# A change to a kernel

A Trainium2 kernel in raw Bass. Each change is traced through the code before it is run; then its result is given, and at the end why.

## The inputs

From the reference program:

~~~python
D_MODEL = 2048
BATCH = 1
SEQ = 256
DEPTH = 2
CHUNK = 64
N_MIXERS = 2
N_LAYERS_A = (DEPTH + 1) // 2
N_LAYERS_B = DEPTH // 2
HEAD_DIM = 64
N_Q_HEADS = D_MODEL // HEAD_DIM
N_KV_HEADS = max(4, N_Q_HEADS // 8)
GQA_GROUP = N_Q_HEADS // N_KV_HEADS
WINDOW = 128
WIN_CHUNKS = WINDOW // CHUNK
QKV_WIDTH = (N_Q_HEADS + 2 * N_KV_HEADS) * HEAD_DIM
SGU_CHUNK = 128
SGU_WIDTH = D_MODEL
SGU_GROUPS = 16
SGU_GROUP_DIM = SGU_WIDTH // SGU_GROUPS
D_FF = -(-8 * D_MODEL // (3 * 256)) * 256
N_MOD = 6
EPS = 1e-6
NEG_INF = -1e30
kernel_name = "hybrid_swa_sink_gmlp_adaln_trunk"
_drawn_inputs = setup_inputs
def setup_inputs(seed: int = 0) -> dict:
    key = jax.random.key(seed)
    ks = jax.random.split(key, 20)
    f32 = jnp.float32
    D = D_MODEL
    T = SGU_CHUNK
    nrm = lambda k, shape, s: jax.random.normal(k, shape, f32) * s
    return {
        "x": nrm(ks[0], (BATCH, SEQ, D), 1.0),
        "c": nrm(ks[1], (BATCH, D), 1.0),
        "w_ada": nrm(ks[2], (DEPTH, D, N_MOD * D), 0.5 * D ** -0.5),
        "b_ada": nrm(ks[3], (DEPTH, N_MOD * D), 0.02),
        "attn_w_qkv": nrm(ks[4], (N_LAYERS_A, D, QKV_WIDTH), D ** -0.5),
        "attn_q_gain": 1.0 + nrm(ks[5], (N_LAYERS_A, HEAD_DIM), 0.05),
        "attn_k_gain": 1.0 + nrm(ks[6], (N_LAYERS_A, HEAD_DIM), 0.05),
        "attn_sinks": nrm(ks[7], (N_LAYERS_A, N_Q_HEADS), 0.5),
        "attn_w_o": nrm(ks[8], (N_LAYERS_A, N_Q_HEADS * HEAD_DIM, D), (N_Q_HEADS * HEAD_DIM) ** -0.5),
        "sgu_w_in": nrm(ks[9], (N_LAYERS_B, D, 2 * SGU_WIDTH), D ** -0.5),
        "sgu_v_gain": 1.0 + nrm(ks[10], (N_LAYERS_B, SGU_WIDTH), 0.05),
        "sgu_w_s": nrm(ks[11], (N_LAYERS_B, SGU_GROUPS, T, T), T ** -0.5),
        "sgu_b_s": 1.0 + nrm(ks[12], (N_LAYERS_B, SGU_GROUPS, T), 0.05),
        "sgu_w_out": nrm(ks[13], (N_LAYERS_B, SGU_WIDTH, D), SGU_WIDTH ** -0.5),
        "ffn_w_gate": nrm(ks[14], (DEPTH, D, D_FF), D ** -0.5),
        "ffn_w_up": nrm(ks[15], (DEPTH, D, D_FF), D ** -0.5),
        "ffn_w_down": nrm(ks[16], (DEPTH, D_FF, D), D_FF ** -0.5),
    }
def setup_inputs(seed=0):
    import zlib
    import numpy as np
    out = dict(_drawn_inputs(seed))
    spreads = {}
    factors = {'attn_q_gain': 8.0,
     'attn_k_gain': 8.0,
     'attn_sinks': 8.0,
     'sgu_v_gain': 6.197,
     'sgu_b_s': 5.385}
    for name, (base, spread) in spreads.items():
        noise = np.random.default_rng([zlib.crc32(name.encode()), seed]).standard_normal(out[name].shape)
        drawn = base * np.exp(spread * noise) if base else spread * noise
        out[name] = __import__('jax').numpy.asarray(drawn.astype(out[name].dtype))
    for name, factor in factors.items():
        out[name] = (out[name] * factor).astype(out[name].dtype)
    return out
~~~

## The kernel

This version passes the check below. Parts that the changes do not touch are left out, as marked.

~~~python
from contextlib import ExitStack
import numpy as np
import concourse.bass as bass
from concourse import mybir
from concourse.alu_op_type import AluOpType as ALU
F32 = mybir.dt.float32
F32R = mybir.dt.float32r
ACT = mybir.ActivationFunctionType
AX = mybir.AxisListType
P = 128
D = 2048
S = 256
DT = D // P
FF = 5632
HEAD = 64
HEADS = D // HEAD
KV_HEADS = 4
PAIRS = HEADS // 2
NWIN = S // HEAD
GROUPS = 16
EPS = 1e-6
NMOD = 6
SH1, SC1, G1, SH2, SC2, G2 = range(NMOD)
RING = 8
KC = 2
NB = 512
BT = NB // P
SPLIT = 4
KI = DT // KC
AHEAD = 4
ADA_BLOCKS = NMOD * D // NB
ADA_PER_VECTOR = D // NB
MOD_COLS = NMOD * D // P
PHASES = [4, 4, 3]
QKV_BLOCKS = (HEADS + 2 * KV_HEADS) * HEAD // NB
OUT_BLOCKS = D // NB
def scores_after(j):
    group, t = divmod(j, PAIRS // KV_HEADS)
    return 8 * (group + 2) + 1 + 2 * t
SCORES_AT = {scores_after(j): j for j in range(PAIRS)}
# ... lines 41 to 46 stand in the diff
              [(QKV_BLOCKS + b, 2 * k + n) for b, k in OUT_ORDER for n in range(2)] +
              [(QKV_BLOCKS + b, k) for b in (2, 3) for k in range(KI)])
V_TURN_AT = {33 + 7 * k: k for k in range(4)}
MIX_AT = {35 + 7 * k: k for k in range(4)}
PARTED_BLOCKS = 5 * ADA_PER_VECTOR
PRO_ITEMS = 2 * ADA_PER_VECTOR * KI
def weave(units, steps, free=2):
    done = [min(steps, steps * (u + 1) // (units - free)) for u in range(units)]
    return [b - a for a, b in zip([0] + done, done)]
ATTN_RATES = [(4, 2), (21, 3.0), (56, 2.7), (70, 2.6), (72, 0)]
def weave_rates(rates, steps):
    per_unit = []
    for end, rate in rates:
        per_unit += [rate] * (end - len(per_unit))
    total, done, out = sum(per_unit), 0.0, []
# ... lines 62 to 67 left out
BODY_SUM_AFTER = 11
# ... lines 69 to 79 left out
class Stretch:
    def __init__(self, before, units, steps, block_units, repeat=1):
        self.units, self.steps, self.repeat, self.block_units = units, steps, repeat, block_units
        self.order = ring_order(steps)
        self.per_body = len(self.order)
        self.ada_items = sum(steps) // KC
        self.item0, self.unit0, self.block0, self.ada0 = before
        self.end = (self.item0 + self.per_body * repeat, self.unit0 + units * repeat,
                    self.block0 + units // block_units * repeat, self.ada0 + self.ada_items * repeat)
# ... lines 89 to 92 left out
    def sums_after(self):
        done, found = 0, {}
        for u, n in enumerate(self.steps):
            for _ in range(n):
                done += 1
                if done % DT == 0:
                    found[max(u - 2, 0)] = done // DT - 1
        return found
def plan():
    attn = Stretch((PRO_ITEMS, 0, 0, PRO_ITEMS), 72, ATTN_STEPS, 8)
    at = attn.end
    ffns = []
    for layer in range(2):
        if layer:
            sgu = Stretch(at, 96, weave(96, 128), 8)
            at = sgu.end
        phases = []
        for ph, blocks in enumerate(PHASES):
            woven = layer == 0 or ph == 0
            up = Stretch(at, 16, BODY_STEPS if woven else [0] * 16, 8, blocks)
            n = 8 * blocks
            down = Stretch(up.end, n, weave(n, ([32, 32, 16] if layer == 0 else [0] * 3)[ph], (2, 2, 8)[ph]), 2 * blocks)
            at = down.end
            phases.append((up, down))
        ffns.append(phases)
# ... lines 118 to 123 stand in the diff
NORM_BLOCKS = [0, 4, 7, 14]
V_BLOCKS = 10
HT = 2
HP = DT // HT
def trunk(nc, x_in, c_in, w_ada, b_ada, w_qkv, q_gain, k_gain, sinks, w_o, w_in, v_gain, w_s, b_s, w_out,
          w_gate, w_up, w_down, const_tiles, const_slopes, out):
    ctx = ExitStack()
    with ctx:
        def sb(name, shape, dt=F32):
            return ctx.enter_context(nc.sbuf_tensor(name, shape, dt))
        def sem(name):
            return ctx.enter_context(nc.semaphore(name))
        x = sb("x", [P, DT, S])
# ... lines 137 to 148 left out
        mod = sb("mod", [P, 2 * MOD_COLS])
        bias_t = sb("bias_t", [P, 2 * MOD_COLS])
# ... lines 151 to 154 left out
        epst = sb("epst", [P, 1])
# ... lines 156 to 158 left out
        qrstd, qroot, smax, den, inv = (small[:, a:b] for a, b in ((0, 16), (16, 32), (32, 36), (36, 40), (40, 44)))
# ... lines 160 to 180 left out
        qbd = area(0, PAIRS // KV_HEADS, NWIN, P)
        kdup = area(2048, KV_HEADS, S)
# ... lines 183 to 186 left out
        qsq = area(7168, BT, S)
        vpad = area(8192, 2, S + HEAD)
        kraw = area(8832, 2, S)
        ksq = area(9344, 2, S)
        abias = [area(9856 + P * i, P) for i in range(2)]
        krstd = area(10112, 512)
        vbuf = area(0, DT, S)
        bs_b = [area(4096, 4, P), area(10240, 4, P)]
        ugate, yf = xr
        ws_raw = [area(8704, 4, P), area(9216, 4, P)]
        ws_t = area(9728, 4, P)
        acc = ctx.enter_context(nc.psum_tensor("acc", [P, 2, BT, S], F32))
        aux = ctx.enter_context(nc.psum_tensor("aux", [P, 4, 512], F32))
        ADA_COLS = aux[:, 3, 0:2 * MOD_COLS]
# ... lines 201 to 207 stand in the diff
        loaded = [sem(f"loaded{s}") for s in range(RING)]
        kdup_loaded = sem("kdup_loaded")
        ws_loaded = [sem("ws_loaded0"), sem("ws_loaded1")]
        out_stored = [sem("out_stored0"), sem("out_stored1")]
        hi_made = sem("hi_made")
        lo_made = sem("lo_made")
        units_done = sem("units_done")
        ada_steps = sem("ada_steps")
        ada_summed = sem("ada_summed")
        mod_made = sem("mod_made")
        acc_read = [sem("acc_read0"), sem("acc_read1")]
        eps_made = sem("eps_made")
        c_made = sem("c_made")
# ... lines 221 to 232 left out
        parts_made = sem("parts_made")
        stat_summed = sem("stat_summed")
        root_made = sem("root_made")
        rstd_made = sem("rstd_made")
        xr_made = sem("xr_made")
        hf_made = sem("hf_made")
        h_hi_made = sem("h_hi_made")
        h_made = sem("h_made")
        att_cleared = sem("att_cleared")
        k_summed = sem("k_summed")
        k_root = sem("k_root")
        k_recip = sem("k_recip")
# ... lines 245 to 250 stand in the diff
        abias_made = sem("abias_made")
        scored = sem("scored")
        biased = sem("biased")
        max_made = sem("max_made")
        negmax_made = sem("negmax_made")
        exp_made = sem("exp_made")
        den_made = sem("den_made")
        inv_made = sem("inv_made")
        probs_made = sem("probs_made")
        p_turned = sem("p_turned")
        p_copied = sem("p_copied")
        o_summed = sem("o_summed")
# ... lines 263 to 275 left out
        def mod_col(layer, m, tile):
            return layer * MOD_COLS + m * DT + tile
# ... lines 278 to 284 left out
        def _(sp):
# ... lines 286 to 293 left out
            def send(slot, source, kind, number):
                if held[slot] is not None and held[slot][0] == "w":
                    sp.wait_ge(lo_made, held[slot][1] + 1)
                elif held[slot] is not None:
# ... lines 298 to 300 left out
            def send_body(st, unit_source, i=0):
                q0 = st.ada0 // KI
                for r, (kind, n) in enumerate(st.order):
                    slot = st.place(r)[0]
                    if kind == "w":
                        send(slot, unit_source(n, i), "w", st.unit0 + st.units * i + n)
                    else:
                        layer, b = divmod(q0 + n // KI, ADA_BLOCKS)
                        send(slot, columns(ada_v[layer][n % KI], b + i), "a", st.ada0 + st.ada_items * i + n)
            sp.wait_ge(rows_loaded, 16)
            for n in range(PRO_ITEMS):
                send(n % RING, columns(ada_v[0][n % KI], n // KI), "a", n)
# ... lines 313 to 317 left out
            def sgu_unit(n, i):
                b, k = divmod(n, KI)
# ... lines 320 to 322 left out
            def send_ffn(layer):
                for ph, (up, down) in enumerate(FFN[layer]):
                    def up_unit(n, i):
                        return columns((gate_v, up_v)[n // KI][layer][n % KI], PHASES[0] * ph + i)
# ... lines 327 to 331 left out
                    body_of = {"w": up.units, "a": up.ada_items}
# ... lines 333 to 337 left out
            send_body(ATTN, attn_unit)
# ... lines 339 to 348 left out
        def _(pool):
            nc.gpsimd.memset(epst[:], EPS).then_inc(eps_made, 1)
            pool.wait_ge(h_made, HP)
            nc.gpsimd.memset(qbd, 0.0)
            nc.gpsimd.memset(vpad[:, :, 0:HEAD], 0.0)
            for i in range(2):
                nc.gpsimd.memset(sc[i][:, 0, 0:HEAD], -1e30)
                last = nc.gpsimd.memset(pr[i][:, 0, 0:HEAD], 0.0)
            last.then_inc(att_cleared, 1)
# ... lines 358 to 368 left out
        def _(act):
# ... lines 370 to 373 left out
            for l in range(2):
                act.dma_start(rows[0:MOD_COLS, 2 + l, :], b_ada[l].rearrange("(t p) -> t p", p=P))\
# ... lines 376 to 378 left out
            for half in range(2):
                for i, g in enumerate((q_gain, k_gain)):
                    act.dma_start(gains[HEAD * half:HEAD * half + HEAD, i:i + 1], g.rearrange("a d -> d a"))\
# ... lines 382 to 384 left out
            def square_block(n, source):
# ... lines 386 to 390 left out
                nc.scalar.activation(sq, source, ACT.Square).then_inc(squared, 1)
            def square_x(sub, b):
                square_block(NORM_BLOCKS[sub] + b, x[:, 4 * b:4 * b + 4, :])
            for b in range(4):
                act.wait_ge(x_turned, b + 1)
                nc.scalar.copy(x[:, 4 * b:4 * b + 4, :], acc[:, b % 2]).then_inc(x_copied, 1)
            act.wait_ge(rows_turned, 2)
            nc.scalar.copy(vgain[:], TURNED[:, DT:2 * DT])
            nc.scalar.copy(bias_t[:], TURNED[:, 2 * DT:2 * DT + 2 * MOD_COLS])
            nc.scalar.copy(sinkt[:], TURNED[:, 240:240 + PAIRS]).then_inc(vecs_copied, 1)
# ... lines 401 to 403 left out
            def square_tiles(sub, block):
                act.wait_ge(parts_made, NORM_BLOCKS[sub] + 3)
                for t in range(BT):
                    if t < BT - 1:
                        act.wait_ge(x_updated, (BT - 1) * (sub - 1) + t + 1)
                    else:
                        act.wait_ge(acc_read[block % 2], block // 2 + 1)
                    nc.scalar.activation(sq[:, t, :], x[:, DT - BT + t, :], ACT.Square).then_inc(tile_squared, 1)
            def norm_root(sub):
                act.wait_ge(stat_summed, sub + 1)
                act.wait_ge(eps_made, 1)
                nc.scalar.activation(root[:], aux[:, 2, 0:S], ACT.Sqrt, bias=epst[:], scale=1.0 / D)\
                    .then_inc(root_made, 1)
            def modulate(sub, k):
                layer, n = sub // 2, HP * sub + k
                scale, shift = (mod_col(layer, m, HT * k) for m in ((SC1, SC2)[sub % 2], (SH1, SH2)[sub % 2]))
                act.wait_ge(xr_made, n + 1)
                act.wait_ge(mod_made, vector_made(layer, (SC1, SC2)[sub % 2]))
                if k >= 4:
                    act.wait_ge(h_made, n - 3)
                for t in range(HT):
                    last = nc.scalar.activation(hf_piece[k % 4][:, t, :], xr_piece[k % 4][:, t, :], ACT.Identity,
                                                bias=mod[:, shift + t:shift + t + 1],
                                                scale=mod[:, scale + t:scale + t + 1])
                last.then_inc(hf_made, 1)
                act.wait_ge(hf_made, n + 1)
                nc.scalar.copy(h_hi[:, HT * k:HT * k + HT, :], hf_piece[k % 4]).then_inc(h_hi_made, 1)
# ... lines 431 to 435 left out
            def split_hi(st, u, i=0):
                slot, round_ = st.places("w", i)[u]
                unit = st.unit0 + st.units * i + u
                act.wait_ge(loaded[slot], 16 * round_)
                if st.unit0 + u >= SPLIT:
                    act.wait_ge(units_done, unit + 1 - SPLIT)
                nc.scalar.copy(w_hi[u % SPLIT][:], ring[slot][:]).then_inc(hi_made, 1)
            def split_stretch(st, after_last, after_unit, i=0, norm=None, later=lambda u: None):
                for u in range(st.units):
                    if u == (AHEAD - 1 if st.unit0 else 1):
                        after_last()
                    if u >= AHEAD:
                        after_unit(u - AHEAD)
                    split_hi(st, u, i)
                    if norm is not None and 2 <= u - 1 < HP:
                        modulate(norm, u - 1)
                    if u >= AHEAD:
                        later(u - AHEAD)
            norm_root(0)
            def read_kv():
                act.wait_ge(units_done, 8)
                act.wait_ge(att_cleared, 1)
                nc.scalar.copy(kraw, acc[:, 0, 0:2, :])
                nc.scalar.activation(ksq, acc[:, 0, 0:2, :], ACT.Square)
                nc.scalar.copy(vpad[:, :, HEAD:], acc[:, 0, 2:4, :]).then_inc(acc_read[0], 1)
            def read_q(g):
                b = 1 + g
                act.wait_ge(units_done, 8 * (b + 1))
# ... lines 464 to 474 stand in the diff
                nc.scalar.activation(abias[j % 2], dist, ACT.Copy, scale=slopes[:, j:j + 1]).then_inc(abias_made, 1)
            def exps(j):
                act.wait_ge(negmax_made, j + 1)
                if j >= 2:
                    act.wait_ge(p_turned, j - 1)
                for n in range(NWIN):
                    k0 = HEAD if n == 0 else 0
                    nc.scalar.activation(pr[j % 2][:, n, k0:], sc[j % 2][:, n, k0:], ACT.Exp,
                                         bias=negmax[j % 2][:, n:n + 1], accum_out=expsum[j % 2][:, n:n + 1])
                nc.scalar.activation(sinkexp[j % 2], negmax[j % 2], ACT.Exp, bias=sinkt[:, j:j + 1])\
                    .then_inc(exp_made, 1)
            def copy_turned(j):
# ... lines 487 to 489 left out
                nc.scalar.copy(pt[j % 2], aux[:, 1, :].rearrange("p (n q) -> p n q", n=NWIN)).then_inc(p_copied, 1)
            def o_hi(j):
                act.wait_ge(o_summed, j + 1)
                nc.scalar.copy(a_hi[:, j, :], aux[:, 2, S * (j % 2):S * (j % 2) + S]).then_inc(a_hi_made, 1)
            def after_out(b, block, sub):
                act.wait_ge(acc_read[block % 2], block // 2 + 1)
                square_x(sub, b)
            def attn_after(u):
# ... lines 498 to 502 left out
                if b == 1 and s == 1:
                    act.wait_ge(k_summed, 1)
                    nc.scalar.activation(krstd, aux[:, 0, :], ACT.Sqrt, bias=epst[:], scale=1.0 / HEAD)\
                        .then_inc(k_root, 1)
                if b == 1 and s in (2, 3):
                    act.wait_ge(v_turned, s - 1)
                    nc.scalar.copy(vtok[:, 2 * (s - 2):2 * (s - 2) + 2, :],
                                   aux[:, 1, :].rearrange("p (n d) -> p n d", n=2)).then_inc(v_copied, 1)
                if u == 10:
                    act.wait_ge(k_normed, 1)
                    kd = kdup.rearrange("p (m two) s -> p two m s", two=2)
                    for half in range(2):
                        for to in range(2):
                            act.dma_start(kd[HEAD * to:HEAD * to + HEAD, half], kraw[HEAD * half:HEAD * half + HEAD])\
                                .then_inc(kdup_loaded, 16)
                if u in TURN_AT:
# ... lines 519 to 530 stand in the diff
                    if j + 1 < PAIRS:
                        bias_of(j + 1)
            def out_after(u):
                if u in OUT_DONE:
                    after_out(OUT_DONE[u], QKV_BLOCKS + OUT_DONE[u], 1)
            split_stretch(ATTN, lambda: start_norm(0), out_after, norm=0, later=attn_after)
            def ffn(layer, start):
                sub, a0 = 2 * layer + 1, A_COUNT[layer]
                after_last = start
                for ph, (up, down) in enumerate(FFN[layer]):
                    gp, upp = up.block0 % 2, (up.block0 + 1) % 2
                    def after_up(i):
                        act.wait_ge(acc_read[upp], (up.block0 + 1) // 2 + 1 + i)
                        nc.scalar.copy(a_hi[:, bass.ds(4 * i, 4), :], hid).then_inc(a_hi_made, 1)
                    def after_gate(i):
                        act.wait_ge(units_done, up.unit0 + up.units * i + 8)
                        act.wait_ge(acc_read[upp], (up.block0 + 1) // 2 + i)
                        nc.scalar.activation(gate, acc[:, gp], ACT.Silu).then_inc(acc_read[gp], 1)
# ... lines 549 to 564 left out
            def store_block(b):
# ... lines 566 to 568 left out
                nc.scalar.copy(x_out[b % 2], aux[:, 0:2, :]).then_inc(out_copied, 1)
# ... lines 570 to 574 left out
            ffn(0, next_norm(1, ATTN.end[2] - 1))
            def sgu_after(u):
# ... lines 577 to 579 left out
                if s == 7 and b < 4:
                    act.wait_ge(units_done, SGU.unit0 + u + 1)
                    nc.scalar.activation(vbuf[:, 4 * b:4 * b + 4, :], acc[:, par], ACT.Gelu).then_inc(acc_read[par], 1)
                    act.wait_ge(acc_read[par], block // 2 + 1)
                    square_block(V_BLOCKS + b, vbuf[:, 4 * b:4 * b + 4, :])
                elif s == 7 and b < 8:
# ... lines 586 to 588 left out
                    nc.scalar.activation(ugate, acc[:, par], ACT.Gelu).then_inc(acc_read[par], 1)
                    act.wait_ge(y_made, b - 3)
                    nc.scalar.copy(a_hi[:, 4 * (b - 4):4 * (b - 4) + 4, :], yf).then_inc(a_hi_made, 1)
                elif s == 7:
                    after_out(b - 8, block, 3)
                if u == 32:
                    act.wait_ge(vstat_summed, 1)
                    nc.scalar.activation(vroot, VSTAT, ACT.Sqrt, bias=epst[:], scale=1.0 / D).then_inc(vroot_made, 1)
                if u in V_TURN_AT:
# ... lines 598 to 600 left out
                    for n in range(2):
                        last = nc.scalar.activation(v_tokens(k)[:, n, :], aux[:, n, :], ACT.Copy,
                                                    scale=vrstd[:, n:n + 1])
                    last.then_inc(vt_copied, 1)
            split_stretch(SGU, next_norm(2, FFN0[2][1].end[2] - 1), sgu_after, norm=2)
            ffn(1, next_norm(3, SGU.end[2] - 1))
            for b in range(OUT_BLOCKS):
                if OUT_TURNS[b] >= FFN1[2][1].units - AHEAD:
                    store_block(b)
        @block.vector
        def _(dve):
# ... lines 612 to 619 left out
            def ada_step(q, s, slot, round_, looped, after_loop, i=0):
                parts_n = ada_parts(q)
                into = ada[:, 0 if looped else q % 2, s % parts_n, :]
                if s % KC == 0:
                    dve.wait_ge(loaded[slot], 16 * round_)
                weight, scale = ring[slot][:, s % KC, :], c_act[:, s:s + 1]
                if s < parts_n:
                    if looped or after_loop or q >= 2:
                        dve.wait_ge(ada_summed, q + i - (0 if looped or after_loop else 1))
                    nc.vector.tensor_scalar(into, weight, scale, None, ALU.mult).then_inc(ada_steps, 1)
                else:
                    dve.wait_ge(ada_steps, DT * (q + i) + s - parts_n + 1)
                    nc.vector.scalar_tensor_tensor(out=into, in0=weight, scalar=scale, in1=into,
                                                   op0=ALU.mult, op1=ALU.add).then_inc(ada_steps, 1)
            def make_mod(q, i=0):
                cols = bass.ds(BT * q + BT * i, BT)
                dve.wait_ge(ada_summed, q + i + 1)
                nc.vector.tensor_tensor(mod[:, cols], ADA_COLS[:, cols], bias_t[:, cols], ALU.add)\
                    .then_inc(mod_made, 1)
            def update_x(layer, m, b, block, end_unit, by_tile=False):
                g = mod_col(layer, m, 4 * b)
                dve.wait_ge(units_done, end_unit)
                dve.wait_ge(mod_made, vector_made(layer, m))
                for t in range(BT):
                    xt = x[:, 4 * b + t, :]
                    last = nc.vector.scalar_tensor_tensor(out=xt, in0=acc[:, block % 2, t, :],
                                                          scalar=mod[:, g + t:g + t + 1], in1=xt,
                                                          op0=ALU.mult, op1=ALU.add)
                    if by_tile and t < BT - 1:
                        last.then_inc(x_updated, 1)
                last.then_inc(acc_read[block % 2], 1)
            def norm_x(sub, k):
                n = HP * sub + k
                if k == 0:
                    dve.wait_ge(root_made, sub + 1)
                    nc.vector.reciprocal(rstd[:], root[:]).then_inc(rstd_made, 1)
# ... lines 656 to 672 left out
            def start_first():
                make_mod(PRO_ITEMS // KI - 1)
                start_norm(0)
            def split_lo(st, u, i=0):
                slot = st.places("w")[u][0]
                dve.wait_ge(hi_made, st.unit0 + st.units * i + u + 1)
                nc.vector.tensor_tensor(w_lo[u % SPLIT][:], ring[slot][:], w_hi[u % SPLIT][:].bitcast(F32),
                                        ALU.subtract).then_inc(lo_made, 1)
            def split_stretch(st, after_last, after_unit, i=0, looped=False, after_loop=False,
                              norm=None, later=lambda u: None):
                step, sums = 0, st.sums_after()
                if looped:
                    sums = {BODY_SUM_AFTER: 0} if st.ada_items else {}
                for u in range(st.units):
                    if u == (AHEAD - 1 if st.unit0 else 1):
                        after_last()
                    if u >= AHEAD:
                        after_unit(u - AHEAD)
                    split_lo(st, u, i)
                    if norm is not None and 2 <= u - 1 < HP:
                        if u < HP:
                            norm_x(norm, u)
                        h_lo_of(norm, u - 1)
                    if u >= AHEAD:
                        later(u - AHEAD)
                    if u - AHEAD in sums:
                        make_mod(st.ada0 // KI + sums[u - AHEAD], i)
                    for _ in range(st.steps[u]):
                        q, s = divmod(step, DT)
                        ada_step(st.ada0 // KI + q, s, *st.places("a", i)[step // KC], looped,
                                 after_loop and q == 0, i)
                        step += 1
            for q in range(PRO_ITEMS // KI):
                for s in range(DT):
                    if q == 0 and s == 0:
                        dve.wait_ge(c_made, 1)
                    n = KI * q + s // KC
                    ada_step(q, s, n % RING, n // RING + 1, False, False)
                    if q == 7 and s == DT // 2:
                        for k in range(3):
                            norm_x(0, k)
                if q == 1:
# ... lines 715 to 718 left out
                if q:
                    make_mod(q - 1)
                if 3 <= q < 7:
                    reduce_x(0, q - 3)
            def norm_k():
                dve.wait_ge(vecs_loaded, 16 * 9)
                nc.vector.scalar_tensor_tensor(out=kgain[:], in0=gains[:, 0:1], scalar=HEAD ** -0.5,
                                               in1=gains[:, 1:2], op0=ALU.mult, op1=ALU.mult).then_inc(kgain_made, 1)
                dve.wait_ge(k_root, 1)
                nc.vector.reciprocal(krstd, krstd).then_inc(k_recip, 1)
# ... lines 729 to 733 left out
            def softmax_in(j):
                t, n_pairs = j % 4, PAIRS // KV_HEADS
                dve.wait_ge(scored, j + 1)
                dve.wait_ge(abias_made, j + 1)
                if j >= 2:
                    dve.wait_ge(exp_made, j - 1)
                for n in range(NWIN):
                    k0 = HEAD if n == 0 else 0
                    last = nc.vector.scalar_tensor_tensor(
                        out=sc[j % 2][:, n, k0:], in0=aux[:, 0, P * n + k0:P * n + P],
                        scalar=qrstd[:, n_pairs * t + n:n_pairs * t + n + 1], in1=abias[j % 2][:, k0:],
                        op0=ALU.mult, op1=ALU.add)
                last.then_inc(biased, 1)
                dve.wait_ge(biased, j + 1)
                nc.vector.tensor_reduce(out=smax, in_=sc[j % 2], axis=AX.X, op=ALU.max).then_inc(max_made, 1)
                dve.wait_ge(max_made, j + 1)
                nc.vector.tensor_scalar(negmax[j % 2], smax, sinkt[:, j:j + 1], -1.0, ALU.max, ALU.mult)\
                    .then_inc(negmax_made, 1)
            def softmax_out(j):
# ... lines 753 to 755 left out
                nc.vector.reciprocal(inv, den).then_inc(inv_made, 1)
                dve.wait_ge(inv_made, j + 1)
                nc.vector.tensor_tensor(pr[j % 2], pr[j % 2], inv.unsqueeze(2).to_broadcast([P, NWIN, P]), ALU.mult)\
                    .then_inc(probs_made, 1)
            def o_lo(j):
                dve.wait_ge(a_hi_made, j + 1)
                nc.vector.tensor_tensor(a_lo[:, j, :], aux[:, 2, S * (j % 2):S * (j % 2) + S],
                                        a_hi[:, j, :].bitcast(F32), ALU.subtract).then_inc(a_made, 1)
            def after_out(layer, m, b, block, end_unit, sub):
                last_block = b == OUT_BLOCKS - 1
                update_x(layer, m, b, block, end_unit, last_block)
                if not last_block:
                    reduce_x(sub, b)
            def attn_after(u):
                b, s = divmod(u, 8)
                if b == 1 and s == 1:
# ... lines 772 to 784 stand in the diff
                if u in OUT_DONE:
                    after_out(0, G1, OUT_DONE[u], QKV_BLOCKS + OUT_DONE[u], u + 1, 1)
            split_stretch(ATTN, start_first, out_after, norm=0, later=attn_after)
            def ffn(layer, start):
                sub, a0 = 2 * layer + 1, A_COUNT[layer]
                after_last = start
                done = 0
                for ph, (up, down) in enumerate(FFN[layer]):
                    gp, upp = up.block0 % 2, (up.block0 + 1) % 2
                    def multiply_up(i):
                        dve.wait_ge(units_done, up.unit0 + up.units * (i + 1))
                        dve.wait_ge(acc_read[gp], up.block0 // 2 + 1 + i)
                        nc.vector.tensor_tensor(hid, acc[:, upp], gate, ALU.mult).then_inc(acc_read[upp], 1)
# ... lines 798 to 802 left out
                    def body(i, after_last, norm, previous=None):
                        def after_unit(u):
                            if u == 0 and previous is not None:
                                hidden_lo(previous)
                        split_stretch(up, after_last, after_unit, i, looped=True, norm=sub if norm else None)
# ... lines 808 to 826 left out
            def next_norm(sub, last):
                def f():
                    last()
                    start_norm(sub)
                return f
            last = ffn(0, next_norm(1, lambda: after_out(
                0, G1, 3, ATTN.end[2] - 1, ATTN.units, 1)))
            def sgu_after(u):
# ... lines 835 to 838 left out
                elif s == 7 and b < 8:
                    dve.wait_ge(acc_read[block % 2], block // 2 + 1)
# ... lines 841 to 849 left out
                if u == 32:
                    dve.wait_ge(vroot_made, 1)
                    nc.vector.reciprocal(vrstd, vroot).then_inc(vrstd_made, 1)
                if u in V_TURN_AT:
# ... lines 854 to 857 left out
                    nc.vector.tensor_tensor(ws_t, aux[:, 2, :].rearrange("p (g t) -> p g t", g=4),
                                            rows_over(mask, 4), ALU.mult).then_inc(ws_masked, 1)
                if u in MIX_AT:
# ... lines 861 to 863 left out
                    for t in range(4):
                        last = nc.vector.scalar_tensor_tensor(
# ... lines 866 to 869 left out
                    last.then_inc(sv_made, 1)
            split_stretch(SGU, next_norm(2, last),
                          sgu_after, after_loop=True, norm=2)
            last = ffn(1, next_norm(3, lambda: after_out(
                1, G1, 3, SGU.end[2] - 1, SGU.end[1], 3)))
            last()
        @block.tensor
        def _(pe):
            def unit(st, u, act_hi, act_lo, kt, first, last_, par, i=0):
                pe.wait_ge(lo_made, st.unit0 + st.units * i + u + 1)
                hi, lo = w_hi[u % SPLIT], w_lo[u % SPLIT]
                for k in range(KC):
                    for t in range(BT):
                        cols, sums = slice(P * t, P * t + P), acc[:, par, t, :]
                        start = first and k == 0 and t % 2 == 0
                        stop = last_ and k == KC - 1
                        nc.tensor.matmul(sums, hi[:, k, cols], act_hi[:, kt + k, :], start=start, stop=False,
                                         skip_group_check=True)
                        nc.tensor.matmul(sums, hi[:, k, cols], act_lo[:, kt + k, :], start=False, stop=False,
                                         skip_group_check=True)
                        done = nc.tensor.matmul(sums, lo[:, k, cols], act_hi[:, kt + k, :], start=False, stop=stop,
                                                skip_group_check=True)
                done.then_inc(units_done, 1)
            def wait_sums_free(block, i=0):
                if block < 2:
# ... lines 895 to 905 stand in the diff
                                                sums[:, part, P * t:P * t + P], ones[:, 0:1],
                                                start=part == 0, stop=part == parts_n - 1, skip_group_check=True)
                done.then_inc(ada_summed, 1)
            def norm_stat(sub):
                by_tile = sub > 0
                blocks = 3 if by_tile else 4
                pe.wait_ge(parts_made, NORM_BLOCKS[sub] + blocks)
                for b in range(blocks):
                    done = nc.tensor.matmul(aux[:, 2, 0:S], ones, parts[:, b, :], start=b == 0, stop=b == 3)
                if by_tile:
                    for t in range(BT):
                        pe.wait_ge(tile_squared, BT * (sub - 1) + t + 1)
                        done = nc.tensor.matmul(aux[:, 2, 0:S], ones, sq[:, t, :], start=False, stop=t == BT - 1)
                done.then_inc(stat_summed, 1)
            def stay_warm(block, count):
                wait_sums_free(block)
                for n in range(count):
                    nc.tensor.matmul(acc[:, block % 2, 0, 0:P], ones, ones, start=True, stop=True,
# ... lines 924 to 928 left out
            for b in range(4):
                if b >= 2:
                    pe.wait_ge(x_copied, b - 1)
                for n in range(2):
                    for t in range(4):
                        done = nc.tensor.transpose(acc[:, b % 2, t, P * n:P * n + P],
# ... lines 935 to 939 left out
            for l in range(2):
                nc.tensor.transpose(TURNED[:, 2 * DT + MOD_COLS * l:2 * DT + MOD_COLS * (l + 1)],
                                    rows[0:MOD_COLS, 2 + l, :], ident[0:MOD_COLS, 0:MOD_COLS])
            for half in range(2):
                done = nc.tensor.matmul(TURNED[HEAD * half:HEAD * half + HEAD, 240:240 + PAIRS], ones[0:1, 0:HEAD],
                                        sink_row[0:1, half:HEADS:2], start=True, stop=True)
            done.then_inc(rows_turned, 1)
            for q in range(PRO_ITEMS // KI):
                if q == PRO_ITEMS // KI - 1:
                    norm_stat(0)
                ada_sum(q, False)
            def turn_v(r):
                if r:
                    pe.wait_ge(v_copied, r)
                for n in range(2):
                    for m in range(2):
                        key0 = HEAD * (2 * r + n)
# ... lines 957 to 969 stand in the diff
                            done = nc.tensor.matmul(QSTAT[HEAD * half:HEAD * half + HEAD, NWIN * t + n:NWIN * t + n + 1],
                                                    qsq[:, t, HEAD * n:HEAD * n + HEAD],
                                                    head_ones[:, HEAD * half:HEAD * half + 1], start=True, stop=True,
                                                    skip_group_check=True)
                done.then_inc(q_summed, 1)
# ... lines 975 to 980 stand in the diff
                    k0 = HEAD if n == 0 else 0
                    done = nc.tensor.matmul(aux[:, 0, P * n + k0:P * n + P], qbd[:, t, n, :],
                                            kdup[:, g, HEAD * (n - 1) + k0:HEAD * (n + 1)], start=True, stop=True,
                                            skip_group_check=True)
                done.then_inc(scored, 1)
            def turn_p(j):
# ... lines 987 to 993 stand in the diff
            def values(j):
                g = j // 4
                pe.wait_ge(p_copied, j + 1)
                if j:
                    pe.wait_ge(a_made, j)
                for n in range(NWIN):
                    for half in range(2):
                        col = S * (j % 2) + HEAD * n
                        done = nc.tensor.matmul(aux[HEAD * half:HEAD * half + HEAD, 2, col:col + HEAD],
                                                vtok[:, n, HEAD * g:HEAD * g + HEAD],
                                                pt[j % 2][:, n, HEAD * half:HEAD * half + HEAD], start=True, stop=True,
                                                skip_group_check=True)
                done.then_inc(o_summed, 1)
            def attn_after(u):
                b, s = divmod(u, 8)
                if b == 1 and s == 1:
                    pe.wait_ge(acc_read[0], 1)
                    nc.tensor.matmul(aux[:, 0, :], head_ones, ksq.rearrange("p m s -> p (m s)"), start=True,
                                     stop=True).then_inc(k_summed, 1)
                if b == 1 and s in (2, 3):
# ... lines 1014 to 1022 stand in the diff
            def run(st, activations, after_unit, i=0, looped=False, order=None):
                sums = st.sums_after() if not looped else {}
                for u in range(st.units):
                    b, v = divmod(u, st.block_units)
                    if order:
                        b, v = order[u]
                    block = st.block0 + b
                    if v == 0:
                        wait_sums_free(block, i)
                    hi, lo, wait_group = activations(b)
                    if wait_group is not None:
# ... lines 1034 to 1040 stand in the diff
            def use_h(sub, first):
                wait = (lambda v: pe.wait_ge(h_made, HP * sub + v + 1)) if first else None
                return h_hi, h_lo, wait
            def use_a(count, per_group, first):
                wait = (lambda v: pe.wait_ge(a_made, count + per_group * (v // 2 + 1))) if first else None
                return a_hi, a_lo, wait
            stay_warm(0, 12)
            run(ATTN, lambda b: use_h(0, b == 0) if b < QKV_BLOCKS else use_a(0, 4, b == QKV_BLOCKS), attn_after,
                order=ATTN_UNITS)
            def ffn(layer):
                sub, a0 = 2 * layer + 1, A_COUNT[layer]
                norm_stat(sub)
                stay_warm(FFN[layer][0][0].block0, 24)
                for ph, (up, down) in enumerate(FFN[layer]):
                    run(up, lambda b: use_h(sub, ph == 0 and b == 0), lambda u: None, looped=True)
                    with pe.Fori(1, up.repeat) as i:
                        run(up, lambda b: use_h(sub, False), lambda u: None, i, looped=True)
# ... lines 1058 to 1062 left out
            def turn_out(b):
                block = FFN1[2][1].block0 + b
                pe.wait_ge(acc_read[block % 2], block // 2 + 1)
                if b:
                    pe.wait_ge(out_copied, b)
                for n in range(2):
                    for t in range(4):
                        done = nc.tensor.transpose(aux[:, n, P * t:P * t + P], x[:, 4 * b + t, P * n:P * n + P], ident)
                done.then_inc(out_turned, 1)
            ffn(0)
            def sgu_after(u):
# ... lines 1074 to 1080 left out
                if u in V_TURN_AT:
# ... lines 1082 to 1087 left out
                    for t in range(4):
                        done = nc.tensor.transpose(aux[:, 2, P * t:P * t + P], ws_raw[k % 2][:, t, :], ident)
# ... lines 1090 to 1092 left out
                    for n in range(2):
                        for t in range(4):
                            done = nc.tensor.transpose(aux[:, n, P * t:P * t + P],
# ... lines 1096 to 1111 left out
            for b in range(OUT_BLOCKS):
                if OUT_TURNS[b] >= FFN1[2][1].units:
                    turn_out(b)
def constant_tiles():
    i = np.arange(P)
    half = i // HEAD
# ... lines 1118 to 1120 left out
    tiles[:, 2] = half[:, None] == half[None, :]
    tiles[:, 3] = np.abs(i[:, None] % HEAD + HEAD - i[None, :])
    tiles[:, 4] = half[None, :] >= half[:, None]
    return tiles
def constant_slopes():
    slope = -(2.0 ** (-8.0 * np.arange(1, HEADS + 1) / HEADS)).astype(np.float32)
    return np.ascontiguousarray(np.repeat(slope.reshape(PAIRS, 2).T, HEAD, axis=0))
# ... lines 1128 to 1141 left out
~~~

## The check

Each version is built for the chip and then run in the instruction-level simulator with its race detector on. The run must end, and the outputs must be finite and agree with the reference within bounds. A version can fail by a data race, a semaphore race, a deadlock, NaN or inf, wrong values, a read of memory that it has not written, or a refusal by the build. The simulator fills memory that was never written with NaN and refuses most reads of bytes that still belong to an earlier tile.

## Change 1, to the kernel above

~~~diff
--- before.py
+++ after.py
@@ -41,6 +41,7 @@
 OUT_AT = {scores_after(j) + 1: j for j in range(PAIRS)}
 TURN_AT = {scores_after(j) + 3: j for j in range(PAIRS)}
 VALUES_AT = {scores_after(j) + 4: j for j in range(PAIRS)}
+STAT_AT = {scores_after(4 * g) - 1: g for g in range(KV_HEADS)}
 OUT_ORDER = [(0, 0), (0, 1), (0, 2), (1, 0), (1, 1), (1, 2), (0, 3), (1, 3)]
 OUT_DONE = {53: 0, 55: 1, 63: 2, 71: 3}
 ATTN_UNITS = ([(b, k) for b in range(QKV_BLOCKS) for k in range(KI)] +
@@ -118,6 +119,7 @@
     return attn, ffns[0], sgu, ffns[1]
 ATTN, FFN0, SGU, FFN1 = plan()
 FFN = [FFN0, FFN1]
+SUMS_BY = [PRO_ITEMS // KI + sum(at <= u for at in ATTN.sums_after()) for u in range(ATTN.units)]
 A_COUNT = [PAIRS, PAIRS + sum(PHASES) + 4]
 A_SGU = PAIRS + sum(PHASES)
 OUT_TURNS = [FFN1[2][1].block_units * (b + 1) + 2 for b in range(4)]
@@ -201,7 +203,7 @@
         TURNED = aux[:, 1, 0:256]
         MIXED = aux[:, 0:2, :].rearrange("p b (t s) -> p (b t) s", t=2)
         VSTAT = aux[:, 2, 0:2]
-        QSTAT = aux[:, 1, 0:16]
+        QSTAT = aux[:, 3, 2 * MOD_COLS:2 * MOD_COLS + 16]
         consts_loaded = sem("consts_loaded")
         rows_loaded = sem("rows_loaded")
         x_loaded = sem("x_loaded")
@@ -245,6 +247,7 @@
         k_normed = sem("k_normed")
         v_turned = sem("v_turned")
         v_copied = sem("v_copied")
+        q_squared = sem("q_squared")
         q_summed = sem("q_summed")
         q_root = sem("q_root")
         q_recip = sem("q_recip")
@@ -464,11 +467,13 @@
                 act.wait_ge(att_cleared, 1)
                 if g:
                     act.wait_ge(scored, 4 * g)
+                nc.scalar.activation(qsq, acc[:, b % 2], ACT.Square).then_inc(q_squared, 1)
                 for half in range(2):
                     hp = slice(HEAD * half, HEAD * half + HEAD)
-                    nc.scalar.copy(qbd[hp, :, :, HEAD * half:HEAD * half + HEAD].rearrange("p t n q -> p (t n) q"),
-                                   acc[hp, b % 2].rearrange("p t (n q) -> p (t n) q", q=HEAD))
-                nc.scalar.activation(qsq, acc[:, b % 2], ACT.Square).then_inc(acc_read[b % 2], 1)
+                    last = nc.scalar.copy(
+                        qbd[hp, :, :, HEAD * half:HEAD * half + HEAD].rearrange("p t n q -> p (t n) q"),
+                        acc[hp, b % 2].rearrange("p t (n q) -> p (t n) q", q=HEAD))
+                last.then_inc(acc_read[b % 2], 1)
             def bias_of(j):
                 if j >= 2:
                     act.wait_ge(biased, j - 1)
@@ -519,12 +524,12 @@
                     copy_turned(TURN_AT[u])
                 if u in VALUES_AT:
                     o_hi(VALUES_AT[u])
+                if u in STAT_AT:
+                    act.wait_ge(q_summed, STAT_AT[u] + 1)
+                    nc.scalar.activation(qroot, QSTAT, ACT.Sqrt, bias=epst[:], scale=1.0 / HEAD)\
+                        .then_inc(q_root, 1)
                 if u in SCORES_AT:
                     j = SCORES_AT[u]
-                    if j % 4 == 0:
-                        act.wait_ge(q_summed, j // 4 + 1)
-                        nc.scalar.activation(qroot, QSTAT, ACT.Sqrt, bias=epst[:], scale=1.0 / HEAD)\
-                            .then_inc(q_root, 1)
                     if j == 0:
                         bias_of(0)
                     exps(j)
@@ -772,13 +777,12 @@
                     norm_k()
                 if u in OUT_AT:
                     softmax_out(OUT_AT[u])
+                if u in STAT_AT:
+                    dve.wait_ge(q_root, STAT_AT[u] + 1)
+                    nc.vector.reciprocal(qrstd, qroot).then_inc(q_recip, 1)
                 if u in SCORES_AT:
-                    j = SCORES_AT[u]
-                    if j % 4 == 0:
-                        dve.wait_ge(q_root, j // 4 + 1)
-                        nc.vector.reciprocal(qrstd, qroot).then_inc(q_recip, 1)
-                        dve.wait_ge(q_recip, j // 4 + 1)
-                    softmax_in(j)
+                    dve.wait_ge(q_recip, SCORES_AT[u] // 4 + 1)
+                    softmax_in(SCORES_AT[u])
                 if u in VALUES_AT:
                     o_lo(VALUES_AT[u])
             def out_after(u):
@@ -895,11 +899,13 @@
                     pe.wait_ge(x_copied, 4)
                 else:
                     pe.wait_ge(acc_read[block % 2], block // 2 + i)
-            def ada_sum(q, looped, i=0):
+            def ada_sum(q, looped, i=0, stats=0):
                 sums, parts_n = ada[:, 0 if looped else q % 2], ada_parts(q)
                 pe.wait_ge(ada_steps, DT * (q + i + 1))
                 if looped or q:
                     pe.wait_ge(mod_made, q + i)
+                if stats:
+                    pe.wait_ge(q_root, stats)
                 for t in range(BT):
                     for part in range(parts_n):
                         done = nc.tensor.matmul(ADA_COLS[:, bass.ds(BT * q + BT * i + t, 1)],
@@ -957,13 +963,9 @@
                         done = nc.tensor.transpose(aux[:, 1, S * n + P * m:S * n + P * m + P],
                                                    vpad[:, m, key0:key0 + P], ident)
                 done.then_inc(v_turned, 1)
-            def q_stat(g):
-                b = 1 + g
-                pe.wait_ge(acc_read[b % 2], b // 2 + 1)
-                if g:
-                    pe.wait_ge(p_copied, 4 * g - 1)
-                else:
-                    pe.wait_ge(v_copied, 2)
+            def q_stat(g, u):
+                pe.wait_ge(q_squared, g + 1)
+                pe.wait_ge(mod_made, SUMS_BY[u])
                 for t in range(4):
                     for n in range(NWIN):
                         for half in range(2):
@@ -975,6 +977,8 @@
             def scores(j):
                 g, t = divmod(j, 4)
                 pe.wait_ge(kdup_loaded, 64)
+                if t == 0:
+                    pe.wait_ge(acc_read[(1 + g) % 2], (1 + g) // 2 + 1)
                 if j:
                     pe.wait_ge(biased, j)
                 for n in range(NWIN):
@@ -987,7 +991,6 @@
                 pe.wait_ge(probs_made, j + 1)
                 if j:
                     pe.wait_ge(p_copied, j)
-                pe.wait_ge(q_root, min((j + 1) // 4 + 1, KV_HEADS))
                 for n in range(NWIN):
                     done = nc.tensor.transpose(aux[:, 1, P * n:P * n + P], pr[j % 2][:, n, :], ident)
                 done.then_inc(p_turned, 1)
@@ -1014,9 +1017,9 @@
                     turn_v(s - 2)
                 if u in VALUES_AT:
                     values(VALUES_AT[u])
+                if u in STAT_AT:
+                    q_stat(STAT_AT[u], u)
                 if u in SCORES_AT:
-                    if SCORES_AT[u] % 4 == 0:
-                        q_stat(SCORES_AT[u] // 4)
                     scores(SCORES_AT[u])
                 if u in TURN_AT:
                     turn_p(TURN_AT[u])
@@ -1034,7 +1037,8 @@
                         wait_group(v)
                     unit(st, u, hi, lo, KC * v, v == 0, v == st.block_units - 1, block % 2, i)
                     if u in sums:
-                        ada_sum(st.ada0 // KI + sums[u], False)
+                        stats = sum(at < u for at in STAT_AT) if st is ATTN else 0
+                        ada_sum(st.ada0 // KI + sums[u], False, stats=stats)
                     if looped and st.ada_items and u == BODY_SUM_AFTER:
                         ada_sum(st.ada0 // KI, True, i)
                     after_unit(u)
~~~

### Trace

1. The diff, hunk by hunk.
   - `STAT_AT`: new unit table.
   - `SUMS_BY`: per-unit target for `mod_made`.
   - `QSTAT`: moves from `aux` bank 1, columns 0:16, to bank 3, columns 192:208, beside `ADA_COLS` 0:192.
   - New semaphore `q_squared`.
   - `read_q`: squares into `qsq` first; the `qbd` copies follow and the last increments `acc_read`.
   - ACT `attn_after`: the root into `qroot` moves to `STAT_AT`.
   - DVE `attn_after`: the reciprocal into `qrstd` moves to `STAT_AT`; `q_recip` is waited at each score unit.
   - `ada_sum`: gains a `q_root` wait.
   - `q_stat(g, u)`: waits `q_squared` and `mod_made`; loses `acc_read`, `p_copied` and `v_copied`.
   - `scores`: gains `acc_read` when t is 0.
   - `turn_p`: loses `q_root`.
   - PE `attn_after`: `q_stat` before `scores`, at `STAT_AT`.
   - `run`: passes `stats`.

2. Unit numbers. `scores_after(0)` = 8*2+1 = 17, `scores_after(4)` = 25, then 33 and 41. So `STAT_AT` = {16: 0, 24: 1, 32: 2, 40: 3}. Scores sit at 17, 19, ..., 47. Every stat unit lies one unit before the group's first score.

3. New place of `QSTAT`. `MOD_COLS` = 6*2048/128 = 96, so the columns are 192 to 207 of 512. It is fp32 PSUM, written by PE and read by ACT, both legal. Are the columns written before ACT reads them? The loops over t, n and half write all 16 columns on both partition halves, and ACT waits `q_summed` ≥ g+1. Closed.

4. Do the `start=True` matmuls damage `ADA_COLS`? The Trainium skill's PSUM page says the first-matmul flag clears written-bits over the bank and quadrants, not data. Each `ada_sum` column group runs its parts back to back on PE, and `q_stat` is never issued inside one. Finished sums keep their data. Closed.

5. Bank 3 between engines. The same page counts two engines in one bank and quadrant as a collision, reads against reads included. Can ACT's root meet DVE's `make_mod` read? `q_stat` waits for every sum issued so far to have been read (`mod_made` ≥ `SUMS_BY[u]`), and the next `ada_sum` waits `q_root` ≥ stats. While a statistic is live no sum is pending, so no `make_mod` reads the bank. PE's writes are kept off ACT's read and off DVE's read by the same two waits. The exclusion holds, if both waits can be met.

6. Base of `SUMS_BY`. `PRO_ITEMS // KI` = 64/8 = 8. The prologue loop makes 0..6 by `make_mod(q - 1)` and `start_first` makes 7, so 8 increments. The count `at <= u` includes a sum made at u itself. In `run`, `if u in sums: ada_sum(...)` stands before `after_unit(u)`, so PE has indeed issued it. Which engine position carries its `make_mod`?

7. DVE order in `split_stretch`, at loop value v: `split_lo(v)`, then `later(v - AHEAD)`, then `if u - AHEAD in sums: make_mod(...)`. For a sum at 32 this is v = 36: first `attn_after(32)`, then `make_mod`. In `attn_after(32)` the new line is `dve.wait_ge(q_root, STAT_AT[u] + 1)`, that is `q_root` ≥ 3. So if a sum unit equals a stat unit, `q_stat` waits for a `make_mod` queued behind a wait that `q_stat` must satisfy. Do 16, 24, 32 or 40 occur in `ATTN.sums_after()`?

8. The attention step total. Two layers need 2*24 = 48 blocks. The prologue does 8; FFN0's bodies do 4+4+3 = 11; its downs do (32+32+16)/16 = 5; SGU does 128/16 = 8; FFN1's first phase does 4. That leaves 12 blocks, 12*16 = 192 steps. The end of `weave_rates` is left out; its visible variables (`total`, `done`, `out`) point to a cumulative share `steps*done/total`, rounded or truncated.

9. Cumulative rates: 8 after unit 3; 8+3(u-3) through unit 20, giving 59; 59+2.7(u-20) through 55, giving 153.5; then 2.6 per unit to 189.9. The scale is 192/189.9 = 1.01106. The recorded unit is the completing unit minus 2.
   - Sum 1 (16 steps): unit 6 reaches 17.2, unit 5 14.2; recorded at 4.
   - Sum 2 (32): unit 11; recorded at 9.
   - Sum 3 (48): unit 16 gives 47.52, unit 17 50.55; recorded at 14 rounded or 15 truncated.
   - Sum 4 (64): unit 21 gives 62.4, unit 22 65.1; recorded at 20.
   - Sum 5 (80): unit 27 gives 78.8, unit 28 81.5; recorded at 26.
   - Sum 6 (96): unit 33 gives 94.1*1.01106 = 95.14, unit 34 gives 96.8*1.01106 = 97.87; recorded at 32 whether rounded or truncated.
   - Sum 7 (112): recorded at 37 or 38.
   - Sum 8 (128): recorded at 43 or 44.
   Sum 6 meets `STAT_AT[32]` = 2. Only an upward rounding would put it at 31.

10. Following unit 32. PE issues the sixth `ada_sum` with stats = 2 (stat units 16 and 24), which passes on `q_root` 2. Then `attn_after(32)` calls `q_stat(2, 32)`, which waits `mod_made` ≥ `SUMS_BY[32]` = 8+6 = 14. DVE has made 13. At v = 36 it stops on `q_root` ≥ 3 ahead of the fourteenth `make_mod`. ACT stops on `q_summed` ≥ 3, which only the blocked `q_stat` gives. PE waits for DVE, DVE for ACT, ACT for PE. No other engine increments `mod_made`, so the cycle is closed.

11. Units 16 and 24, for comparison. With no sum at 16, `SUMS_BY[16]` = 8+3 = 11. The third `make_mod` stands at v = 18 or 19, before v = 20 where `attn_after(16)` waits. Unit 24 needs 12, made at v = 24, before v = 28. Both pass, so the stop comes only in the third group.

12. `qsq` and `qbd`. `read_q(g)` overwrites them after `scored` ≥ 4g. `q_stat(g-1)` precedes those scores on PE, whose matmuls complete in program order by the TensorE page. `scores` at t = 0 waits the `acc_read` attached to the last `qbd` copy; for g = 0 that is `acc_read[1]` ≥ 1. The first half's copy precedes it on ACT's strict FIFO queue, as the earlier form's copies preceded the square. No fault follows there.

13. `qrstd` at unit 24. The reciprocal may overwrite values that `softmax_in(3)` at unit 23 reads. DVE itself waited `biased` ≥ 4 inside `softmax_in(3)`, so those reads are over. The later `q_recip` wait covers the new values. `turn_p` no longer shares its bank with `QSTAT`, so its removed wait guarded nothing that remains. The removed `v_copied` wait guarded `aux` bank 1, and `turn_p(0)` waits `probs_made`, which follows the whole first group's statistics. Closed as far as the printed lines show.

14. Weighing. The bank exclusion is sound, but its wait includes a sum whose `make_mod` is queued behind DVE's wait on the same statistic. By the block count and rates this coincidence falls at unit 32, and the cycle holds on every schedule. The remaining doubt is the omitted rounding in `weave_rates`. The forecast is a deadlock in attention, at the third group's statistic.

Verdict before the run: it deadlocks (chance of passing: 14 in 100).

### Result

The version deadlocked.

~~~text
DeadlockException: Deadlock detected!
simulate(): machine quiescent with 42 timeline(s) still parked — deadlock:
  core 0 I-10827: parked on SemWait { wait: SyncWait { sync_type: semaphore, id: 121, ant_name: Some("mod_made"), wait_mode: sem_ge_imm, wait_value: Some(14), wait_reg: None }, receive_overhead_ns: 29 }
  core 0 I-2616: parked on SemWait { wait: SyncWait { sync_type: semaphore, id: 145, ant_name: Some("h_made"), wait_mode: sem_ge_imm, wait_value: Some(24), wait_reg: None }, receive_overhead_ns: 8 }
  core 0 I-2965: parked on SemWait { wait: SyncWait { sync_type: semaphore, id: 166, ant_name: Some("p_turned"), wait_mode: sem_ge_imm, wait_value: Some(7), wait_reg: None }, receive_overhead_ns: 4 }
[cut]
~~~

## Trying a fix

Step 10 found it: the parked `mod_made` 14 is the wait of `q_stat(2, 32)`. The `p_turned` 7 is likely `copy_turned(6)`, which stands before ACT's root. The cut message omits DVE. A repair must queue `make_mod` before `later`, matching PE's order.

~~~diff
--- before.py
+++ after.py
@@ -699,8 +699,8 @@
                             norm_x(norm, u)
                         h_lo_of(norm, u - 1)
+                    if u - AHEAD in sums:
+                        make_mod(st.ada0 // KI + sums[u - AHEAD], i)
                     if u >= AHEAD:
                         later(u - AHEAD)
-                    if u - AHEAD in sums:
-                        make_mod(st.ada0 // KI + sums[u - AHEAD], i)
                     for _ in range(st.steps[u]):
                         q, s = divmod(step, DT)
~~~

The sum at unit 32 needs only DVE steps, earlier `mod_made` increments and `q_root` 2, all ahead of DVE's new `make_mod` place. Then `q_stat(2, 32)` gets its 14, and `turn_p(6)` and the root follow. Bank 3 stays exclusive, since both waits remain. Only the attention stretch visibly passes `later` to DVE. The risk is a fault in units 33 to 71 that the stop hid; unit 40 needs 15, made before its wait. Chance of passing: 89 in 100.

The patched version passed the check.

The run confirms that the changed order ends the deadlock; the patched version was not run on a chip. The patch cures the fault and keeps the change, but everywhere in attention the sum's read now precedes the unit's attention work. "A repair must queue" overstates: by the code, `run` could instead issue `ada_sum` after `after_unit`, with both counts adapted, untested. `copy_turned(6)` remains a guess at a left-out wait line.

## Why change 1 failed

The deciding rule comes from the code: a wait may not need an increment queued behind another wait that depends on it. Before the change the statistic lay in `aux` bank 1, apart from the sums, and waited for no sum, so the place of `make_mod` behind `later` was harmless. A chip would hang too: the queues and waits are the program's own, and the Trainium skill's hang page names unsatisfiable semaphore waits as a cause (not run).

The trace in hindsight. The forecast was right. Step 10 decided it, resting on steps 7 to 9.

Step 10 is likely false in "ACT stops on `q_summed` ≥ 3": ACT meets `copy_turned(6)` first at unit 32. The cycle needs PE either way.

Steps 8 and 9 rested on left-out lines, the end of `weave_rates` and `BODY_STEPS`. The value 14 fits both but does not settle the rounding alone, since a sum recorded at 31 also gives 14. The stop does: a sum at 31 would have its `make_mod` at loop value 35, before `attn_after(32)`, and moving `make_mod` ahead of `later` in the same loop value cured the deadlock.

Step 11 fits a stop that comes only in the third group. The patched version passes without touching the accesses that steps 12 and 13 cover.

To carry over. When a new wait requires every sum issued up to a unit to have been read, check for each sum it counts, first of all one issued at the same unit, that the reading engine does not queue that read behind a wait that depends on the new waiter.
